# A change to a kernel

A Trainium2 kernel in raw Bass. Each change is traced through the code before it is run; then its result is given, and at the end why.

## The inputs

From the reference program:

~~~python
D_MODEL = 1024
BATCH = 1
SEQ = 256
DEPTH = 2
CHUNK = 64
HG_HEADS = 4
HG_DK = 128
HG_W = HG_HEADS * HG_DK
RET_HEADS = 4
RET_DK = 128
RET_DV = 256
RET_QK = RET_HEADS * RET_DK
RET_V = RET_HEADS * RET_DV
ML_HEADS = 4
ML_DK = 128
ML_DV = 256
ML_QK = ML_HEADS * ML_DK
ML_V = ML_HEADS * ML_DV
CONV_W = 4
D_FF = 4 * D_MODEL
EPS = 1e-6
GATE_CAP = 15.0
ROPE_BASE = 10000.0
N_EVEN = (DEPTH + 1) // 2
N_ODD = DEPTH // 2
EVEN_IN = 4 * HG_W + 2 * RET_QK + 2 * RET_V
EVEN_OUT = HG_W + RET_V
ODD_IN = 2 * ML_QK + 2 * ML_V + 2 * ML_HEADS
DEPTH_2 = 1
N_HEADS_ATTN = 8
HEAD_DIM = 64
ATTN_WIDTH = N_HEADS_ATTN * HEAD_DIM
MOBA_BLOCK = 256
MOBA_TOPK = 3
Q_CHUNK = 32
ROPE_THETA = 500000.0
ROT_DIM = HEAD_DIM // 4
CONV_WIDTH = 512
CONV_K = 3
N_BRANCH = 2
IN_COLS = 3 * ATTN_WIDTH + 3 * CONV_WIDTH + N_BRANCH * D_MODEL
N_GROUPS = 4
EXPERTS_PER_GROUP = 8
N_EXPERTS = N_GROUPS * EXPERTS_PER_GROUP
TOPK_IN_GROUP = 2
D_EXPERT = 512
MOE_BLOCK = 128
N_MOD = 6
def setup_inputs(seed=0):
    out = dict(first_inputs(seed))
    for name, value in second_inputs(seed + 1).items():
        if name != "x":
            out[name + "_2"] = value
    return out
def setup_inputs(seed=0):
    import zlib
    import numpy as np
    out = dict(_drawn_inputs(seed))
    spreads = {}
    factors = {'hg_lower_bound': 2.865,
     'od_conv_b': 6.742,
     'b_ada_2': 5.265,
     'g_norm1_2': 8.0,
     'g_norm2_2': 35.877,
     'g_q_2': 64.0,
     'g_k_2': 64.0,
     'conv_b_2': 64.0,
     'b_rg_2': 64.0,
     'b_re_2': 64.0,
     'w_pa_2': 3.709}
    for name, (base, spread) in spreads.items():
        noise = np.random.default_rng([zlib.crc32(name.encode()), seed]).standard_normal(out[name].shape)
        drawn = base * np.exp(spread * noise) if base else spread * noise
        out[name] = __import__('jax').numpy.asarray(drawn.astype(out[name].dtype))
    for name, factor in factors.items():
        out[name] = (out[name] * factor).astype(out[name].dtype)
    return out
~~~

## The kernel

This version passes the check below. Parts that the changes do not touch are left out, as marked.

~~~python
from contextlib import ExitStack
import numpy as np
import concourse.bass as bass
from concourse import mybir
F32 = mybir.dt.float32
ALU = mybir.AluOpType
ACT = mybir.ActivationFunctionType
AX = mybir.AxisListType
P = 128
T = 256
TT = T // P
D = 1024
# ... lines 13 to 15 left out
NB = 512
# ... lines 17 to 19 left out
QK = 128
AH, AD = 8, 64
NE, NG, EG, DE = 32, 4, 8, 512
# ... lines 23 to 27 left out
EV_IN, EV_OUT = 10, 3
MLP_B = 2 * (FF // NB)
OD_IN, OD_OUT = 6, 2
IN2, PA, PB, WO = 10, 1, 1, 2
B_EV_IN = 0
B_EV_OUT = B_EV_IN + EV_IN
B_MLP0 = B_EV_OUT + EV_OUT
B_OD_IN = B_MLP0 + MLP_B
B_OD_OUT = B_OD_IN + OD_IN
# ... lines 37 to 53 left out
C_STEP = C_PLACE + 64
C_KEEP = C_STEP + 8
M_LEV = 0
M_DEC = M_LEV + 8 * P
M_CS = M_DEC + 4 * 3 * P
M_END = M_CS + 4 * 64
R_G = 0
R_CW = 32
R_CB = 64
R_G1, R_G2 = 72, 80
R_CW2 = 88
R_CB2 = 100
R_C = 104
R_END = 112
PROJ_BLOCKS = ([B_EV_IN + b for b in range(EV_IN)] + [B_OD_IN + b for b in range(OD_IN)]
# ... lines 69 to 75 stand in the diff
MIX_OD = [(4, 0, 2048, 0), (6, 1, 2048, 0), (5, 0, 2560, 4), (7, 1, 2560, 4)]
Y_BLOCKS = [B_EV_OUT + EV_OUT - 1, B_OD_OUT + OD_OUT - 1]
NGRP = FF // NB
RELUS = 2 + 3 * (NGRP - 1)
ADA_PARTS = 2
AR_END = 14592
CAP = 32
GRP = 4
QUADS = NE // GRP
QB = 3 * GRP
MOE_BLOCKS = QUADS * QB
MOE_SLOTS = (10, 6, 7, 3, 1, 9, 5, 4, 2, 0, 8)
NSLOT = len(MOE_SLOTS)
def moe_block_slot(j):
    return MOE_SLOTS[j % NSLOT]
# ... lines 91 to 99 left out
def layer_phase(b):
    return (b >= B_MLP0) + (b >= B_OD_IN) + (b >= B_MLP1) + (b >= B_IN2)
def relus(l, g):
    return RELUS * l + 2 + 3 * g
def shape_constants():
# ... lines 105 to 127 left out
    mix[:, M_LEV:M_LEV + P] = s == t
    for n in range(7):
        m = 1 << n
        mix[:, M_LEV + (n + 1) * P:M_LEV + (n + 2) * P] = (
# ... lines 132 to 134 left out
        at = M_DEC + h * 3 * P
# ... lines 136 to 145 left out
def block_program(nc, A, out):
    ctx = ExitStack()
    with ctx:
        sems = {}
        def sem(name):
            if name not in sems:
                sems[name] = ctx.enter_context(nc.semaphore(name))
            return sems[name]
# ... lines 154 to 163 left out
        AR = sb("arena", P, AR_END)
# ... lines 165 to 177 left out
        PS = ctx.enter_context(nc.psum_tensor("PS", [P, 8, NB], F32))
        GB = PR[:, 0, 0:D]
        def ar(at, *shape):
            n = int(np.prod(shape))
            v = AR[:, at:at + n]
            if len(shape) == 1:
                return v
            names = "abcd"[:len(shape)]
            return v.rearrange(f"p ({' '.join(names)}) -> p {' '.join(names)}",
                               **{c: k for c, k in zip(names[:-1], shape[:-1])})
        K1 = 1024
        QT, KTT, BT = ar(0, 4, T), ar(K1, 4, T), ar(2 * K1, 4, T)
        EX = [ar((3 + i) * K1, K1) for i in range(2)]
        QS = [ar((5 + i) * K1, 4, T) for i in range(2)]
# ... lines 192 to 197 stand in the diff
        LB = ar(3 * K1, 3, 512)
        BO = ar(10 * K1, 512)
        LF = ar(5 * K1, 2, 512)
        RR = XN[:, :, :]
        RT = ar(0, 8, T)
        PT = ar(2 * K1, 4, 3 * P)
        HB = ar(4 * K1, 2 * K1)
        YT = ar(8 * K1, 12, T)
        CR = ar(11 * K1, 8 * (T + 3))
        CRv = CR.rearrange("p (a b) -> p a b", a=8)
        CT = ar(0, 8, T)
        HBW = ar(6 * K1, 4, 3 * P)
        GR = AR[0:4, 4 * K1:6 * K1].rearrange("p (a b) -> p a b", a=8)
        T2 = ar(0, 8, T)
# ... lines 212 to 225 left out
        AC = PRF[:, 2 * K1:5 * K1].rearrange("p (a b) -> p a b", a=ADA)
# ... lines 227 to 230 left out
        def product_sums(b):
            m = SEVEN.index(b)
# ... lines 233 to 241 left out
        def part_rows(b):
# ... lines 243 to 249 left out
            if b >= B_OD_IN:
# ... lines 251 to 275 left out
        def midb(ap, n):
            return ap.unsqueeze(1).to_broadcast([P, n, ap.shape[1]])
        def moe_slot(j):
# ... lines 279 to 287 left out
            if s == WSLOTS + 5:
                return AR[:, 2 * K1:2 * K1 + BW]
            at = AR_END - (WSLOTS + 4 - s) * BW
            return AR[:, at:at + BW]
# ... lines 292 to 318 left out
        def row_loads(queue, loads):
            for at, col, src in loads:
                queue.dma_start(ROWS[at:at + src.shape[0], col:col + P], src).then_inc(sem("rows_in"), 16)
# ... lines 322 to 336 left out
        def _(sp):
            def load(b, src):
# ... lines 339 to 341 left out
                sp.dma_start(W[:, s, :].rearrange("p (k n) -> p k n", n=src.shape[2]), src)\
# ... lines 343 to 347 left out
            def ld(name, dst, src):
                sp.dma_start(dst, src).then_inc(sem(name), 16)
# ... lines 350 to 352 left out
            def expert_load(j, at=slice(0, BW)):
                q, kind, x = j // QB, j % QB // GRP, j % GRP
                e = q * GRP + x
                src = (w1f[e * D:(e + 1) * D], w3f[e * D:(e + 1) * D], w2f[e * DE:(e + 1) * DE])[kind]
                sp.dma_start(moe_slot(j)[:, at], src.rearrange("(p k) n -> p (k n)", p=P)[:, at])\
                  .then_inc(sem(f"slot{moe_block_slot(j)}_full"), 16)
            for b in range(EV_IN):
# ... lines 360 to 362 left out
                elif b == 2:
                    row_loads(nc.sync, ROW_LOADS[1:])
                    ld("mix_in", MX, A["mix"])
                    ld("mix_in", CK[:, P:C_KEEP], A["keep"][:, P:C_KEEP])
# ... lines 367 to 370 left out
            def ada_load(l, i):
# ... lines 372 to 375 left out
                src = n_type(A["w_ada_2"][0], n // ADA_PARTS * NB)[:, k, :]
                sp.dma_start(AWH[i % len(AWH)], src).then_inc(sem(f"ada{i % len(AWH)}_full"), 16)
# ... lines 378 to 391 left out
            for b in range(OD_IN):
                load(B_OD_IN + b, n_type(A["od_w_in"][0], b * NB))
# ... lines 394 to 407 left out
            def last_load(x, half):
                e, at = NE - GRP + x, slice(half * NB, (half + 1) * NB)
                src = w2f[e * DE:(e + 1) * DE].rearrange("(p k) n -> p k n", p=P)
                dst = moe_slot(MOE_BLOCKS - GRP + x).rearrange("p (k n) -> p k n", k=4)
                sp.dma_start(dst[:, :, at], src[:, :, at]).then_inc(sem(f"last{half}_full"), 16)
# ... lines 413 to 435 left out
            sp.wait_ge(sem("part_sum"), len(SEVEN))
# ... lines 437 to 460 left out
        def _(pool):
# ... lines 462 to 475 left out
                                        ALU.add, ALU.add).then_inc(sem("mean_ready"), 1)
                pool.wait_ge(sem("mean_ready"), powers[0])
                nc.gpsimd.tensor_tensor(ST[:, at:at + 1], ST[:, at:at + 1], ST[:, 192:193], ALU.pow)\
                    .then_inc(sem("rstd_ready"), 1)
            def norm_powers(n):
                mean_power(0, None, "x_sq", 3 * n + 1)
                mean_power(1, 4, "x_sq", 3 * n + 3)
            def y_powers(r):
                mean_power(2, None, "y_sq", 3 * r + 1)
                mean_power(3, 5, "y_sq", 3 * r + 3)
            def gains(r, name, count):
                pool.wait_ge(sem(name), count)
                nc.gpsimd.dma_start(GB, A["norm_g"][r // 2, 1 + 2 * (r % 2)].partition_broadcast(P))\
                    .then_inc(sem("gain_in"), 16)
# ... lines 490 to 503 stand in the diff
            t1 = PR[:, 1, 0:512].rearrange("p (h d) -> p h d", h=8)
            t2 = PR[:, 1, 512:1024].rearrange("p (h d) -> p h d", h=8)
            steps = [0]
            def rope_step(out_, in0, in1, op):
                nc.gpsimd.tensor_tensor(out_, in0, in1, op).then_inc(sem("rope_step"), 1)
                steps[0] += 1
                pool.wait_ge(sem("rope_step"), steps[0])
            for tt in range(TT):
                cos = midb(MX[:, M_CS + tt * 64:M_CS + tt * 64 + 64], 8)
                sin = midb(MX[:, M_CS + 128 + tt * 64:M_CS + 128 + tt * 64 + 64], 8)
                x1, x2 = x[:, tt, :, 0, :], x[:, tt, :, 1, :]
                rope_step(t1, x1, cos, ALU.mult)
                rope_step(t2, x2, sin, ALU.mult)
                rope_step(r[:, tt, :, 0, :], t1, t2, ALU.subtract)
# ... lines 518 to 541 left out
        def _(pe):
# ... lines 543 to 564 left out
            def proj_block(b, norm=None):
                s, n = slot_of(b), proj_n[0]
                pe.wait_ge(sem(f"slot{s}_full"), fulls(b))
                if n >= 2:
                    pe.wait_ge(sem("proj_taken"), n - 1)
                for tt in range(TT):
                    if norm == 4:
                        pe.wait_ge(sem("hT_ready"), 16 + tt + 1)
                        pe.wait_ge(sem("hT_high"), tt + 1)
                    elif norm is not None:
                        pe.wait_ge(sem("hT_ready"), 4 * norm + 2 * tt + 2)
                    for k in range(KT):
                        last = mm(PS[:, 2 * (n % 2) + tt, :], HT[:, k, tt * P:(tt + 1) * P], wn(s)[:, k, :],
                                  start=(k == 0), stop=(k == KT - 1))
                last.then_inc(sem("block_used"), 1)
                proj_n[0] += 1
            def seven_block(b):
                s, n, m = slot_of(b), proj_n[0], SEVEN.index(b)
                w = wn(s)
                b11, t1, b21, b22 = w[:, 0:4, 0:T], w[:, 0:4, T:NB], w[:, 4:8, 0:T], w[:, 4:8, T:NB]
                t2, t3, t4 = product_sums(b)
                s1, s2, s3, s4 = row_sums(b)
                bank = 2 * (n % 2)
                x, z, y = PS[:, bank, 0:T], PS[:, bank + 1, 0:T], PS[:, bank + 1, T:NB]
                def product(at, lhs, rhs, first):
                    for k in range(4):
                        last = mm(at, lhs[:, k, :], rhs[:, k, :], start=(first and k == 0), stop=(k == 3),
                                  skip_group_check=not first)
                    return last
                pe.wait_ge(sem(f"slot{s}_full"), fulls(b))
                pe.wait_ge(sem("row_sums"), 1 + layer_phase(b))
                pe.wait_ge(sem("col_sums"), 2 * m + 1)
                pe.wait_ge(sem("proj_taken"), n - 1)
                product(x, HT[:, 0:4, 0:P], b11, True).then_inc(sem("proj_part"), 1)
                product(y, s1, t1, True).then_inc(sem("proj_part"), 1)
                pe.wait_ge(sem("part_read"), 4 * m + 1)
                product(x, s2, t2, False).then_inc(sem("proj_part"), 1)
                pe.wait_ge(sem("part_read"), 4 * m + 2)
                product(y, s4, b22, False)
                pe.wait_ge(sem("part_read"), 4 * m + 3)
                product(x, s3, t3, False).then_inc(sem("proj_part"), 1)
                product(z, HT[:, 4:8, 0:P], b21, True).then_inc(sem("proj_part"), 1)
                pe.wait_ge(sem("part_read"), 4 * m + 4)
                pe.wait_ge(sem("col_sums"), 2 * m + 2)
                product(x, HT[:, 4:8, P:T], t4, False).then_inc(sem("block_used"), 1)
                proj_n[0] += 1
# ... lines 611 to 656 left out
            proj_block(B_EV_IN, 0)
            seven_block(B_EV_IN + 1)
# ... lines 659 to 662 left out
            seven_block(B_EV_IN + 2)
# ... lines 664 to 669 left out
            nc.tensor.transpose(PS[:, 4, 0:R_END], ROWS[0:R_END, 0:P], IDN[0:R_END, 0:R_END])
            nc.tensor.transpose(PS[:, 5, 0:48], ROWS[0:48, P:2 * P], IDN[0:48, 0:48])\
                .then_inc(sem("cols_ready"), 1)
            seven_block(B_EV_IN + 3)
            pe.wait_ge(sem("mix_in"), 32)
            pe.wait_ge(sem("hg_lf"), 1)
            pe.wait_ge(sem("hg_kT"), 2)
            for tt in range(TT):
                for h in range(4):
                    last = mm(PS[:, 6 + tt, h * P:(h + 1) * P], LF[:, tt, h * P:(h + 1) * P],
                              CK[:, C_TRI:C_TRI + P], start=True, stop=True)
            last.then_inc(sem("hg_b_raw"), 1)
            def level(n):
                if n == 0:
                    pe.wait_ge(sem("hg_qT"), 2)
# ... lines 685 to 691 stand in the diff
                bank = 4 + 2 * (n % 2)
                if n == 8:
                    for h in range(4):
                        last = mm(PS[:, bank, h * P:(h + 1) * P], k[:, h, 0:P], q[:, h, P:T],
                                  start=True, stop=True)
                else:
                    for tt in range(TT):
                        for h in range(4):
                            last = mm(PS[:, bank + tt, h * P:(h + 1) * P], k[:, h, tt * P:(tt + 1) * P],
                                      q[:, h, tt * P:(tt + 1) * P], start=True, stop=True)
                last.then_inc(sem("hg_prod"), 1)
# ... lines 703 to 709 stand in the diff
                    level(n)
            seven_block(B_EV_IN + 8)
            pe.wait_ge(sem("hg_masked"), 8)
            pe.wait_ge(sem("hg_s01"), 1)
            for tt in range(TT):
                for h in range(4):
                    o = PS[:, 6 + tt, h * P:(h + 1) * P]
                    last = mm(o, SC[:, 4 * tt + h, :], PR[:, tt, 2 * NB + h * P:2 * NB + (h + 1) * P],
                              start=True, stop=(tt == 0))
                    if tt:
                        last = mm(o, S01[:, h, :], PR[:, 0, 2 * NB + h * P:2 * NB + (h + 1) * P],
                                  start=False, stop=True)
            last.then_inc(sem("mix_out"), 1)
            pe.wait_ge(sem("rope_done"), 1)
# ... lines 724 to 729 left out
            seven_block(B_EV_IN + 9)
# ... lines 731 to 741 left out
            def values(col, n, dens=None, tile0=None):
                pe.wait_ge(sem("score_p"), 4 * n)
                for tt in range(TT):
                    for h in range(4):
                        v = slice(col + h * RV_D, col + (h + 1) * RV_D)
                        o = PS[:, 4 + 2 * tt + h // 2, (h % 2) * RV_D:(h % 2 + 1) * RV_D]
                        parts = [(PT[:, h, 0:P], 0)] if tt == 0 else [(PT[:, h, P:2 * P], 0), (PT[:, h, 2 * P:3 * P], 1)]
                        for i, (left, st) in enumerate(parts):
                            last = mm(o, left, PR[:, st, v], start=(i == 0), stop=(i == len(parts) - 1))
                        if dens is not None:
                            for i, (left, st) in enumerate(parts):
                                last = mm(dens[:, tt, h:h + 1], left, ONE[:, 0:1],
                                          start=(i == 0), stop=(i == len(parts) - 1))
# ... lines 755 to 760 left out
            out_block(B_EV_OUT, YT, 0, True, False, tile1=[("proj_taken", EV_IN)])
# ... lines 762 to 765 left out
            def seven_up(l, g):
                b = MLP_BASES[l] + g
                s, m = slot_of(b), SEVEN.index(b)
# ... lines 769 to 785 left out
                pe.wait_ge(sem("col_sums"), 2 * m + 1)
# ... lines 787 to 795 left out
                pe.wait_ge(sem("col_sums"), 2 * m + 2)
# ... lines 797 to 843 left out
            proj_block(B_OD_IN, 2)
            seven_block(B_OD_IN + 1)
# ... lines 846 to 851 left out
            seven_block(B_OD_IN + 2)
            pe.wait_ge(sem("gates_taken"), 1)
            pe.wait_ge(sem("proj_taken"), EV_IN + 2)
# ... lines 855 to 858 left out
            seven_block(B_OD_IN + 3)
# ... lines 860 to 870 left out
            proj_block(B_OD_IN + 4)
            pe.wait_ge(sem("conv_done"), 1)
            scores(CT, (("wexp_in", 1),) * 4)
            pe.wait_ge(sem("proj_taken"), EV_IN + 5)
            values(1024, 2, dens=PS[:, 0:2, 0:4], tile0="mix_out")
            seven_block(B_OD_IN + 5)
            mixed_T(MIX_OD[:2], "od_y_half", (1, 2))
            pe.wait_ge(sem("mix_T"), 7)
            out_block(B_OD_OUT, YT, 0, True, False, tile1=[("mix_T", 8), ("proj_taken", EV_IN + OD_IN)])
# ... lines 880 to 886 left out
            E0 = EV_IN + OD_IN
            proj_block(B_IN2_AT[0], 4)
            for b in range(1, 4):
                seven_block(B_IN2_AT[b])
# ... lines 891 to 895 left out
            seven_block(B_IN2_AT[4])
# ... lines 897 to 907 left out
            seven_block(B_IN2_AT[5])
# ... lines 909 to 915 left out
            seven_block(B_IN2_AT[6])
# ... lines 917 to 928 left out
            seven_block(B_IN2_AT[7])
# ... lines 930 to 938 left out
            seven_block(B_IN2_AT[8])
            pe.wait_ge(sem("pa_taken"), 1)
            out_block(B_PB, YBT, 0, True, True, bank=4, mark=False)
            seven_block(B_IN2_AT[9])
# ... lines 943 to 1075 left out
        def _(act):
            a = nc.scalar.activation
            chain = [0]
            def link(ins):
                chain[0] += 1
                ins.then_inc(sem("act_step"), 1)
                act.wait_ge(sem("act_step"), chain[0])
            n_proj = [0]
            def evac(cols, func, scale=1.0):
                n = n_proj[0]
                act.wait_ge(sem("block_used"), PROJ_BLOCKS[n] + 1)
                src = PS[:, 2 * (n % 2):2 * (n % 2) + 2, :]
                a(PR[:, :, cols:cols + NB], src, func, scale=scale).then_inc(sem("proj_taken"), 1)
                n_proj[0] += 1
                act.wait_ge(sem("proj_taken"), n + 1)
# ... lines 1091 to 1094 left out
            def part(b, i):
                m, bank = SEVEN.index(b), part_bank(b)
                at = (0, 512, T, 768)[i]
                src = PS[:, bank + 1, T:NB] if i == 1 else PS[:, bank, 0:T]
                act.wait_ge(sem("proj_part"), 5 * m + i + 1)
                a(part_rows(b)[:, at:at + T], src, ACT.Copy).then_inc(sem("part_read"), 1)
            def parts(b):
                for i in range(4):
                    part(b, i)
            def finish(b, cols, func=ACT.Copy, scale=1.0):
                m, n = SEVEN.index(b), PROJ_BLOCKS.index(b)
                act.wait_ge(sem("part_sum"), m + 1)
                act.wait_ge(sem("block_used"), b + 1)
                last = a(PR[:, 1, cols:cols + T], PS[:, 2 * (n % 2), 0:T], func, scale=scale)
                if func != ACT.Copy or scale != 1.0:
                    top, low = PR[:, 0, cols:cols + NB], PR[:, 1, cols + T:cols + NB]
                    a(top, top, func, scale=scale)
                    last = a(low, low, func, scale=scale)
                last.then_inc(sem("proj_taken"), 1)
                n_proj[0] += 1
                act.wait_ge(sem("proj_taken"), n + 1)
# ... lines 1116 to 1133 left out
            evac(0, ACT.Silu)
            parts(B_EV_IN + 1)
            finish(B_EV_IN + 1, NB, ACT.Sigmoid)
            part(B_EV_IN + 2, 0)
            part(B_EV_IN + 2, 1)
            act.wait_ge(sem("hg_qT_raw"), 1)
            for tt in range(TT):
                a(QT[:, :, tt * P:(tt + 1) * P], PS[:, 4 + tt, :].rearrange("p (h t) -> p h t", h=4), ACT.Copy)\
                    .then_inc(sem("hg_qT"), 1)
            part(B_EV_IN + 2, 2)
            act.wait_ge(sem("hg_f"), 1)
            a(LF, PR[:, :, NB:2 * NB], ACT.Ln).then_inc(sem("hg_lf"), 1)
            part(B_EV_IN + 2, 3)
            part(B_EV_IN + 3, 0)
            part(B_EV_IN + 3, 1)
            finish(B_EV_IN + 2, 2 * NB)
            part(B_EV_IN + 3, 2)
            act.wait_ge(sem("cols_ready"), 2)
            link(a(GC[:, 8:R_END], PS[:, 4, 8:R_END], ACT.Copy))
            a(BC[:, :], PS[:, 5, 0:48], ACT.Copy).then_inc(sem("cols_taken"), 1)
            part(B_EV_IN + 3, 3)
            act.wait_ge(sem("hg_b_raw"), 1)
            for tt in range(TT):
                a(BT[:, :, tt * P:(tt + 1) * P], PS[:, 6 + tt, :].rearrange("p (h t) -> p h t", h=4), ACT.Copy)\
                    .then_inc(sem("hg_bT"), 1)
            finish(B_EV_IN + 3, 3 * NB, ACT.Silu)
            a(CS, GC[:, R_C:R_C + 8], ACT.Silu).then_inc(sem("c_silu"), 1)
            kinds = {4: (ACT.Copy, 1.0), 5: (ACT.Copy, QK ** -0.5), 6: (ACT.Copy, 1.0), 7: (ACT.Copy, 1.0)}
# ... lines 1162 to 1176 stand in the diff
                a(dst, src, ACT.Square).then_inc(sem(name), 1)
            squares(PS[:, 6:8, :], HB[:, 0:1024].rearrange("p (a b) -> p a b", a=2), "mix_out", 1, "mix_sq")
            for q in range(4):
                tt, half = q // 2, q % 2
                act.wait_ge(sem("ret_T_raw"), q + 1)
                a(RT[:, 4 * half:4 * half + 4, tt * P:(tt + 1) * P],
                  PS[:, 4 + half, :].rearrange("p (h t) -> p h t", h=4), ACT.Copy).then_inc(sem("ret_T"), 1)
            parts(B_EV_IN + 9)
            finish(B_EV_IN + 9, 9 * NB, ACT.Silu)
            def shifted_norm(n):
                for tt in range(TT):
                    act.wait_ge(sem("xT_ready"), 4 * n + 2 * tt + 2)
                    for k in range(4, KT):
                        last = a(HT[:, k, tt * P:(tt + 1) * P], PS[:, 5 + 2 * tt, (k - 4) * P:(k - 3) * P],
                                 ACT.Identity, bias=MC[:, 2 * (n - 4), k:k + 1], scale=GM[:, n - 4, k:k + 1])
# ... lines 1192 to 1202 left out
            def mlp(l, base):
# ... lines 1204 to 1207 left out
                def relu(dst, src):
                    a(dst, src, ACT.Relu).then_inc(sem("hid_relu"), 1)
# ... lines 1210 to 1216 left out
                for g in range(1, NGRP):
                    b = base + g
                    parts(b)
                    act.wait_ge(sem("block_used"), b + 1)
                    relu(HID[:, 4 * g:4 * g + 2, P:T], PS[:, part_bank(b), 0:T].rearrange("p (f t) -> p f t", f=2))
                    act.wait_ge(sem("part_sum"), SEVEN.index(b) + 1)
# ... lines 1223 to 1256 left out
            evac(0, ACT.Copy)
            parts(B_OD_IN + 1)
            finish(B_OD_IN + 1, NB)
# ... lines 1260 to 1268 left out
            parts(B_OD_IN + 2)
# ... lines 1270 to 1274 left out
            part(B_OD_IN + 3, 0)
            part(B_OD_IN + 3, 1)
            finish(B_OD_IN + 2, 2 * NB)
            act.wait_ge(sem("gate_dve"), 2)
            a(GR[:, 6, :], GR[:, 5, :], ACT.Exp, scale=-1.0).then_inc(sem("gates_done"), 1)
            part(B_OD_IN + 3, 2)
            part(B_OD_IN + 3, 3)
            finish(B_OD_IN + 3, 3 * NB)
# ... lines 1283 to 1286 left out
            evac(4 * NB, ACT.Sigmoid)
# ... lines 1288 to 1295 left out
            part(B_OD_IN + 5, 0)
            head_squares(1)
            for i in range(1, 4):
                part(B_OD_IN + 5, i)
            finish(B_OD_IN + 5, 5 * NB, ACT.Sigmoid)
# ... lines 1301 to 1306 left out
            evac(0, ACT.Copy)
            parts(IN[1])
            part(IN[2], 0)
            part(IN[2], 1)
            finish(IN[1], NB)
            for tt in range(TT):
                a(HB[:, tt * D:(tt + 1) * D], PR[:, tt, 0:D], ACT.Square).then_inc(sem("mix_sq"), 1)
            part(IN[2], 2)
            part(IN[2], 3)
            parts(IN[3])
            finish(IN[2], 2 * NB)
# ... lines 1318 to 1322 left out
            finish(IN[3], 3 * NB)
            parts(IN[4])
# ... lines 1325 to 1329 left out
            part(IN[5], 0)
            part(IN[5], 1)
            finish(IN[4], 4 * NB)
# ... lines 1333 to 1335 left out
            part(IN[5], 2)
# ... lines 1337 to 1340 left out
            part(IN[5], 3)
            for h in range(5, AH):
                logit_exps(h)
            finish(IN[5], 5 * NB)
# ... lines 1345 to 1348 left out
            parts(IN[6])
# ... lines 1350 to 1353 left out
            part(IN[7], 0)
            part(IN[7], 1)
            finish(IN[6], 6 * NB, ACT.Sigmoid)
            part(IN[7], 2)
            part(IN[7], 3)
# ... lines 1359 to 1366 left out
            finish(IN[7], 7 * NB, ACT.Sigmoid)
            for b in range(8, 10):
                parts(IN[b])
                finish(IN[b], b * NB, ACT.Sigmoid)
# ... lines 1371 to 1412 left out
        def _(dve):
            v = nc.vector
            chain = [0]
            def link(ins):
                chain[0] += 1
                ins.then_inc(sem("dve_step"), 1)
                dve.wait_ge(sem("dve_step"), chain[0])
            def tell(ins, name, value):
                ins.then_inc(sem(name), 1)
                dve.wait_ge(sem(name), value)
# ... lines 1423 to 1427 left out
            def norm(gain, shift=None):
# ... lines 1429 to 1435 left out
                for q in range(4):
                    tt, half = q // 2, q % 2
                    dst = HT[:, 4 * half:4 * half + 4, tt * P:(tt + 1) * P]
                    src = PS[:, 4 + q, :].rearrange("p (k t) -> p k t", k=4)
                    if shift is None:
                        dve.wait_ge(sem("xT_ready"), 4 * n + q + 1)
                        v.tensor_tensor(dst, src, colb(gain[:, 4 * half:4 * half + 4], P), ALU.mult)\
                            .then_inc(sem("hT_ready"), 1)
                    elif half == 0:
                        dve.wait_ge(sem("xT_ready"), 4 * n + q + 1)
                        for j in range(4):
                            k = 4 * half + j
                            last = v.tensor_scalar(dst[:, j, :], src[:, j, :], gain[:, k:k + 1], shift[:, k:k + 1],
# ... lines 1449 to 1451 left out
            def residual(r):
# ... lines 1453 to 1457 left out
                def added(tt, at, count):
                    tell(v.scalar_tensor_tensor(X[:, tt, at], XN[:, tt, at], ST[:, 2 + tt:3 + tt], X[:, tt, at],
# ... lines 1460 to 1483 left out
            def col_sums(b):
                m, s = SEVEN.index(b), slot_of(b)
                w = wn(s)
                b11, b12, b22 = w[:, 0:4, 0:T], w[:, 0:4, T:NB], w[:, 4:8, T:NB]
                t2, t3, _ = product_sums(b)
                dve.wait_ge(sem(f"slot{s}_full"), fulls(b))
                if m:
                    dve.wait_ge(sem("proj_part"), 5 * m - 4)
                link(v.tensor_tensor(t3, b22, b12, ALU.subtract))
                if m:
                    dve.wait_ge(sem("proj_part"), 5 * m - 2)
                link(v.tensor_tensor(t2, t3, b11, ALU.add))
                tell(v.tensor_tensor(b12, b12, b11, ALU.subtract), "col_sums", 2 * m + 1)
            def last_sum(b):
                m = SEVEN.index(b)
                t2, _, t4 = product_sums(b)
                if m:
                    dve.wait_ge(sem("proj_part"), 5 * m - 1)
                v.tensor_tensor(t4, wn(slot_of(b))[:, 4:8, 0:T], t2, ALU.subtract).then_inc(sem("col_sums"), 1)
            def part_sums(b, cols):
                m, n = SEVEN.index(b), PROJ_BLOCKS.index(b)
                c = part_rows(b)
                dve.wait_ge(sem("part_read"), 4 * m + 4)
                dve.wait_ge(sem("proj_part"), 5 * m + 5)
                link(v.tensor_tensor(PR[:, 0, cols:cols + NB], c[:, 0:NB], PS[:, 2 * (n % 2) + 1, :], ALU.add))
                tell(v.tensor_tensor(PR[:, 1, cols + T:cols + NB], c[:, NB:NB + T], c[:, NB + T:2 * NB], ALU.add),
                     "part_sum", m + 1)
# ... lines 1511 to 1518 left out
            def head_norm(src, sq, groups, width, g, gate, tmp, name, value, gate_at=None):
                v.tensor_reduce(ST[:, 16:16 + groups], sq, AX.X, ALU.add).then_inc(sem("sums_ready"), 1)
                rstd()
                link(v.tensor_tensor(tmp, src, colb(ST[:, 16:16 + groups], width), ALU.mult))
                link(v.tensor_tensor(tmp, tmp, midb(g, groups), ALU.mult))
# ... lines 1524 to 1526 left out
                for tt in range(TT):
                    tell(v.tensor_tensor(gate[tt], gate[tt], tmp[:, tt * half:(tt + 1) * half, :], ALU.mult),
# ... lines 1529 to 1535 left out
            tell(v.tensor_tensor(LB, LB, midb(BO, 3), ALU.subtract), "lb_shifted", 1)
            col_sums(B_EV_IN + 1)
            last_sum(B_EV_IN + 1)
# ... lines 1539 to 1542 left out
            link(v.tensor_tensor(BO, BO, LB[:, 0, :], ALU.mult))
            link(v.tensor_scalar(LB[:, 1, :], BO, -1.0, 1.0, ALU.mult, ALU.add))
            col_sums(B_EV_IN + 2)
            last_sum(B_EV_IN + 2)
            part_sums(B_EV_IN + 1, NB)
            dve.wait_ge(sem("proj_taken"), 2)
            F = PR[:, :, NB:2 * NB]
            link(v.tensor_tensor(F, F, midb(LB[:, 1, :], 2), ALU.mult))
            tell(v.tensor_tensor(F, F, midb(BO, 2), ALU.add), "hg_f", 1)
            col_sums(B_EV_IN + 3)
            last_sum(B_EV_IN + 3)
            part_sums(B_EV_IN + 2, 2 * NB)
            dve.wait_ge(sem("hg_fT_raw"), 1)
            for tt in range(TT):
                tell(v.tensor_scalar(KTT[:, :, tt * P:(tt + 1) * P],
# ... lines 1558 to 1570 stand in the diff
                    ev = ex.rearrange("p (n x m) -> p n x m", x=2, m=m)
                    groups = 1024 // (2 * m)
                    ref = bv[:, :, 0, m - 1:m].to_broadcast([P, groups, m])
                    if n == 7:
                        link(v.tensor_copy(ev[:, :, 1, :], bv[:, :, 1, :]))
                    else:
                        link(v.tensor_tensor(ev[:, :, 1, :], bv[:, :, 1, :], ref, ALU.subtract))
                    tell(v.tensor_tensor(ev[:, :, 0, :], ref, bv[:, :, 0, :], ALU.subtract), "hg_diff", n)
                else:
                    bv = BT.rearrange("p h (c m) -> p h c m", c=4)
                    ev = ex.rearrange("p (h c m) -> p h c m", h=4, c=4)
                    def end(c):
                        return bv[:, :, c, CH - 1:CH].to_broadcast([P, 4, CH])
                    link(v.tensor_copy(ev[:, :, 2, :], bv[:, :, 2, :]))
                    link(v.tensor_tensor(ev[:, :, 3, :], bv[:, :, 3, :], end(2), ALU.add))
                    link(v.tensor_tensor(ev[:, :, 1, :], end(1), bv[:, :, 1, :], ALU.subtract))
                    link(v.tensor_tensor(ev[:, :, 0, :], end(0), bv[:, :, 0, :], ALU.subtract))
                    tell(v.tensor_tensor(ev[:, :, 0, :], ev[:, :, 0, :], end(1), ALU.add), "hg_diff", n)
            def masked(n):
# ... lines 1590 to 1618 stand in the diff
            dve.wait_ge(sem("mix_sq"), 1)
            dve.wait_ge(sem("head_in"), 80)
            gate = [PR[:, tt, 1536:2048].rearrange("p (h d) -> p h d", h=4) for tt in range(TT)]
            dve.wait_ge(sem("proj_taken"), 4)
            head_norm(PS[:, 6:8, :].rearrange("p b (h d) -> p (b h) d", h=4),
                      HB[:, 0:1024].rearrange("p (g d) -> p g d", g=8), 8, HG_D, HN[:, 0:128], gate,
                      ar(6 * K1, 8, 128), "ev_y", 1)
            part_sums(B_EV_IN + 9, 9 * NB)
            for h in range(4):
                dve.wait_ge(sem("score_raw"), h + 1)
                tell(v.tensor_tensor(PT[:, h, :], PS[:, 4 + h, 0:3 * P],
                                     MX[:, M_DEC + h * 3 * P:M_DEC + (h + 1) * 3 * P], ALU.mult), "score_p", h + 1)
            dve.wait_ge(sem("mix_sq"), 2)
            gate = [PR[:, tt, 4096:5120].rearrange("p (h d) -> p h d", h=4) for tt in range(TT)]
            dve.wait_ge(sem("proj_taken"), 10)
# ... lines 1634 to 1659 left out
            def up_sums(l, g):
                b = MLP_BASES[l] + g
                m, c = SEVEN.index(b), part_rows(b).rearrange("p (f t) -> p f t", t=P)
# ... lines 1663 to 1666 left out
                tell(v.tensor_tensor(HID[:, 4 * g + 2:4 * g + 4, P:T], c[:, 4:6, :], c[:, 6:8, :], ALU.add),
                     "part_sum", m + 1)
            def ada_sums(l, i):
                buf, n = i % len(AWH), ADA * ADA_PARTS * l + i
                dve.wait_ge(sem(f"ada{buf}_full"), 16 * (ADA * ADA_PARTS // len(AWH) * l + i // len(AWH) + 1))
                acc, part = AC[:, i // ADA_PARTS, :], i % ADA_PARTS
                for k in range(KT // ADA_PARTS):
                    c = CS[:, part * (KT // ADA_PARTS) + k:part * (KT // ADA_PARTS) + k + 1]
                    if part == 0 and k == 0:
# ... lines 1676 to 1679 left out
            def mlp_rows(l, base):
# ... lines 1681 to 1689 left out
                tell(v.tensor_tensor(XN[:, 0, NB:D], XN[:, 0, NB:D], PS[:, 4, :], ALU.add), "y_rows", 3 * l + 1)
                dve.wait_ge(sem("y_part"), p0 + 6)
                link(v.tensor_tensor(YA1, YA1, PS[:, 5, :], ALU.add))
                tell(v.tensor_tensor(XN[:, 1, NB:D], YA1, PS[:, 3, :], ALU.add), "y_rows", 3 * l + 2)
                dve.wait_ge(sem("block_used"), base + MLP_B)
                tell(v.tensor_tensor(XN[:, 1, 0:NB], YA1, PS[:, 6, :], ALU.add), "y_rows", 3 * l + 3)
            def mlp(l, base):
# ... lines 1697 to 1699 left out
                col_sums(base + 1)
                last_sum(base + 1)
                for g in range(1, NGRP):
                    if g < NGRP - 1:
                        col_sums(base + g + 1)
                        last_sum(base + g + 1)
# ... lines 1706 to 1721 left out
            row_halves(B_OD_IN)
            col_sums(B_OD_IN + 1)
            last_sum(B_OD_IN + 1)
            dve.wait_ge(sem("gate_in"), 48)
            tell(v.tensor_scalar(G4[:, 2:4], G4[:, 0:2], 1.0 / GCAP, None, ALU.mult), "gate_dve", 1)
            link(v.memset(CRv[:, :, 0:3], 0.0))
            col_sums(B_OD_IN + 2)
            last_sum(B_OD_IN + 2)
            part_sums(B_OD_IN + 1, NB)
# ... lines 1731 to 1735 left out
            tell(v.tensor_tensor(GR[:, 5, :], GR[:, 1, :], GR[:, 4, :], ALU.add), "gate_dve", 2)
            col_sums(B_OD_IN + 3)
            last_sum(B_OD_IN + 3)
            part_sums(B_OD_IN + 2, 2 * NB)
# ... lines 1740 to 1750 left out
            part_sums(B_OD_IN + 3, 3 * NB)
# ... lines 1752 to 1761 left out
            for at in (0, T):
                link(v.tensor_tensor(HBW[:, :, at:at + P], HBW[:, :, at:at + P],
                                     midb(CK[:, C_CAU:C_CAU + P], 4), ALU.mult))
            for h in range(4):
                dve.wait_ge(sem("score_raw"), 4 + h + 1)
                tell(v.scalar_tensor_tensor(PT[:, h, :], PS[:, 4 + h, 0:3 * P], QK ** -0.5, HBW[:, h, :],
                                            ALU.mult, ALU.mult), "score_p", 4 + h + 1)
            col_sums(B_OD_IN + 5)
            last_sum(B_OD_IN + 5)
            tile = [HB[:, tt * D:(tt + 1) * D] for tt in range(TT)]
            for tt in range(TT):
# ... lines 1773 to 1780 left out
                tell(v.tensor_tensor(tile[tt].rearrange("p (g d) -> p g d", g=4),
                                     PS[:, 4 + 2 * tt:6 + 2 * tt, :].rearrange("p b (h d) -> p (b h) d", h=2),
                                     colb(den, RV_D), ALU.mult), "ml_o", tt + 1)
            for tt in range(TT):
# ... lines 1785 to 1787 left out
                link(v.tensor_tensor(heads, heads, midb(HN[:, 384:640], 4), ALU.mult))
            for half in range(2):
                if half:
                    part_sums(B_OD_IN + 5, 5 * NB)
                dve.wait_ge(sem("proj_taken"), EV_IN + 5 + half)
                for tt in range(TT):
                    gate = PR[:, tt, 2048 + half * NB:2560 + half * NB]
                    tell(v.tensor_tensor(gate, gate, tile[tt][:, half * NB:(half + 1) * NB], ALU.mult),
# ... lines 1796 to 1807 left out
            for b in range(1, 3):
                col_sums(IN[b])
                last_sum(IN[b])
            part_sums(IN[1], NB)
# ... lines 1812 to 1816 left out
            col_sums(IN[3])
            rstd()
            for tt in range(TT):
                if tt:
                    last_sum(IN[3])
                    part_sums(IN[2], 2 * NB)
# ... lines 1823 to 1825 left out
                for i in range(2):
                    link(v.tensor_tensor(qk[:, 8 * i:8 * i + 8, :], qk[:, 8 * i:8 * i + 8, :],
                                         midb(HN[:, 640 + 64 * i:704 + 64 * i], 8), ALU.mult))
                cos = midb(CK[:, C_CS2 + tt * 8:C_CS2 + tt * 8 + 8], 16)
                sin = midb(CK[:, C_CS2 + 16 + tt * 8:C_CS2 + 24 + tt * 8], 16)
# ... lines 1831 to 1839 left out
            E0 = EV_IN + OD_IN
            col_sums(IN[4])
            last_sum(IN[4])
            part_sums(IN[3], 3 * NB)
            col_sums(IN[5])
            last_sum(IN[5])
            part_sums(IN[4], 4 * NB)
            for h in range(AH):
                dve.wait_ge(sem("at_s_raw"), h + 1)
                tell(v.tensor_tensor(AS[:, h, :], PS[:, 4 + h % 4, 0:3 * P], CK[:, C_NEG:C_NEG + 3 * P], ALU.add),
                     "at_s", h + 1)
                if h % 4 == 3:
# ... lines 1852 to 1855 left out
                    tell(v.tensor_scalar(top, top, -(AD ** -0.5), None, ALU.mult), "at_max", h // 4 + 1)
            col_sums(IN[6])
            last_sum(IN[6])
            part_sums(IN[5], 5 * NB)
            dve.wait_ge(sem("proj_taken"), E0 + 6)
            link(v.memset(UTv[:, :, 0:2], 0.0))
            tell(v.tensor_tensor(PR[:, :, 1536:2048], PR[:, :, 1536:2048], PR[:, :, 2560:3072], ALU.mult),
# ... lines 1863 to 1865 left out
            col_sums(IN[7])
            last_sum(IN[7])
            part_sums(IN[6], 6 * NB)
            dve.wait_ge(sem("mix_out"), 5)
            tell(v.tensor_tensor(YA.rearrange("p t (h d) -> p (t h) d", h=AH),
                                 PS[:, 6:8, :].rearrange("p b (h d) -> p (b h) d", h=AH),
                                 colb(ST[:, 48:64], AD), ALU.mult), "ya_ready", 1)
            col_sums(IN[8])
            last_sum(IN[8])
            part_sums(IN[7], 7 * NB)
# ... lines 1876 to 1893 left out
            col_sums(IN[9])
            last_sum(IN[9])
            part_sums(IN[8], 8 * NB)
            dve.wait_ge(sem("block_used"), B_PB + 1)
            for half in range(2):
                if half:
                    part_sums(IN[9], 9 * NB)
# ... lines 1901 to 1903 left out
                tell(v.tensor_tensor(ga[half], ga[half], gb[half], ALU.add), "merged", half + 1)
            def gated_residual(pieces):
                for i, (tt, at, name, count) in enumerate(pieces):
# ... lines 1907 to 1909 left out
                    tell(v.tensor_tensor(X[:, tt, at], X[:, tt, at], XN[:, tt, at], ALU.add), "x_new", 13 + i)
# ... lines 1911 to 1919 left out
            link(v.tensor_tensor(L, PS[:, 4, 0:128].rearrange("p (t n) -> p t n", t=2)[:, :, 0:NG + NE],
                                 midb(RB[:, :], TT), ALU.add))
# ... lines 1922 to 1930 left out
            def first_max(x, width, mx, hot):
                link(v.tensor_reduce(mx, x, AX.X, ALU.max))
                link(v.tensor_tensor(hot, x, colb(mx, width), ALU.is_equal))
                link(v.tensor_tensor(hot, hot, midb(CK[:, C_FIRST:C_FIRST + width], TT), ALU.mult))
# ... lines 1935 to 1938 left out
            tell(v.tensor_tensor(ST[:, 72:80].rearrange("p (t g) -> p t g", t=TT), gl, colb(ST[:, 64:66], NG),
                                 ALU.subtract), "r_rows", 1)
            sel = st(64, TT, EG, NG)
            for tt in range(TT):
                link(v.tensor_tensor(sel[:, tt, :, :], el[:, tt, :, :].rearrange("p g e -> p e g"),
                                     midb(hg[:, tt, :], EG), ALU.mult))
# ... lines 1945 to 1950 left out
            tell(v.tensor_tensor(ST[:, 96:98], ST[:, 68:70], ST[:, 66:68], ALU.subtract), "r_rows", 2)
            link(v.tensor_tensor(st(384, TT, EG), h1, h2, ALU.add))
            for tt in range(TT):
                link(v.tensor_tensor(SEL[:, tt, :].rearrange("p (g e) -> p g e", g=NG), colb(hg[:, tt, :], EG),
                                     midb(st(384, TT, EG)[:, tt, :], NG), ALU.mult))
# ... lines 1956 to 1978 left out
            for tt in range(TT):
                link(v.tensor_tensor(CWC[:, tt, :].rearrange("p (g e) -> p g e", g=NG), colb(hg[:, tt, :], EG),
                                     midb(h1[:, tt, :], NG), ALU.mult))
# ... lines 1982 to 2031 left out
def kernel(**inputs):
# ... lines 2033 to 2040 left out
    for name, a in arrays.items():
        A[name[3:]] = nc.dram_tensor(name, a.shape, F32, kind="ExternalInput").ap()
# ... lines 2043 to 2046 left out
~~~

## The check

Each version is built for the chip and then run in the instruction-level simulator with its race detector on. The run must end, and the outputs must be finite and agree with the reference within bounds. A version can fail by a data race, a semaphore race, a deadlock, NaN or inf, wrong values, a read of memory that it has not written, or a refusal by the build. The simulator fills memory that was never written with NaN and refuses most reads of bytes that still belong to an earlier tile.

## Change 1, to the kernel above

~~~diff
--- before.py
+++ after.py
@@ -69,7 +69,7 @@
                + B_IN2_AT)
 MLP_BASES = (B_MLP0, B_MLP1)
 UPS = [[base + g for g in range(1, FF // NB)] for base in MLP_BASES]
-SEVEN = ([B_EV_IN + b for b in (1, 2, 3, 8, 9)] + UPS[0] + [B_OD_IN + b for b in (1, 2, 3, 5)]
+SEVEN = ([B_EV_IN + b for b in range(1, EV_IN)] + UPS[0] + [B_OD_IN + b for b in (1, 2, 3, 5)]
          + UPS[1] + B_IN2_AT[1:])
 SUM_BUFS = ((0, 2, 3), (3, 0, 2), (2, 3, 0))
 MIX_EV = [(6, 0, 1536, 0), (7, 1, 1536, 0), (4, 0, 4096, 4), (5, 0, 4608, 8), (6, 1, 4096, 4), (7, 1, 4608, 8)]
@@ -192,6 +192,11 @@
         KS = [ar((7 + i) * K1, 4, T) for i in range(2)]
         SC = ar(9 * K1, 8, P)
         TMP = ar(10 * K1, K1)
+        def level_half(v, n, side):
+            if n == 8:
+                return v[:, :, side * P:(side + 1) * P]
+            m = 1 << (n - 1)
+            return v.rearrange("p h (n x m) -> p (h n) x m", x=2, m=m)[:, :, side, :]
         ROWS = ar(9 * K1, 2 * P)
         S01 = ar(11 * K1, 4, P)
         MX = ar(11 * K1 + 512, M_END)
@@ -490,14 +495,7 @@
             nc.gpsimd.memset(ST[:, 192:224], -0.5).then_inc(sem("half_ready"), 1)
             pool.wait_ge(sem("half_ready"), 1)
             norm_powers(0)
-            pool.wait_ge(sem("hg_kT"), 2)
-            pool.wait_ge(sem("mix_in"), 32)
-            for n in range(8):
-                pool.wait_ge(sem("hg_exp"), n + 1)
-                if n >= 2:
-                    pool.wait_ge(sem("hg_prod"), n)
-                nc.gpsimd.tensor_tensor(KS[n % 2], KTT, EX[n % 2].rearrange("p (a b) -> p a b", a=4),
-                                        ALU.mult).then_inc(sem("hg_ks"), 1)
+            nc.gpsimd.memset(AR[:, 6 * K1:9 * K1], 0.0).then_inc(sem("half_ready"), 1)
             pool.wait_ge(sem("proj_taken"), 6)
             x = PR[:, :, 2048:3072].rearrange("p t (h x d) -> p t h x d", x=2, d=64)
             r = RR.rearrange("p t (h x d) -> p t h x d", x=2, d=64)
@@ -685,7 +683,6 @@
                     q, k = QT, KTT
                 else:
                     pe.wait_ge(sem("hg_qs"), n)
-                    pe.wait_ge(sem("hg_ks"), n)
                     q, k = QS[(n - 1) % 2], KS[(n - 1) % 2]
                 if n >= 2:
                     pe.wait_ge(sem("hg_masked"), n - 1)
@@ -703,7 +700,7 @@
             pe.wait_ge(sem("cols_taken"), 2)
             level(0)
             for b, levels in ((4, (1, 2)), (5, (3, 4)), (6, (5, 6)), (7, (7, 8))):
-                proj_block(B_EV_IN + b)
+                seven_block(B_EV_IN + b)
                 if b == 4:
                     pe.wait_ge(sem("hg_bT"), 2)
                 for n in levels:
@@ -1162,15 +1159,32 @@
             def level_exp(n):
                 act.wait_ge(sem("hg_diff"), n)
                 a(EX[(n - 1) % 2], EX[(n - 1) % 2], ACT.Exp).then_inc(sem("hg_exp"), 1)
-            def even_evac(b):
-                evac(b * NB, *kinds[b])
-            for levels, b in (((1, 2, 3, 4), 4), ((5, 6), 5), ((7, 8), 6), ((), 7)):
-                for n in levels:
-                    level_exp(n)
-                even_evac(b)
+            for b, levels in ((4, (1, 2, 3, 4)), (5, (5, 6)), (6, (7, 8)), (7, ())):
+                at = B_EV_IN + b
+                if b > 4:
+                    part(at, 0)
+                    part(at, 1)
+                    finish(at - 1, (b - 1) * NB, *kinds[b - 1])
+                    part(at, 2)
+                    for n in levels:
+                        level_exp(n)
+                    part(at, 3)
+                else:
+                    level_exp(1)
+                    part(at, 0)
+                    level_exp(2)
+                    part(at, 1)
+                    part(at, 2)
+                    level_exp(3)
+                    part(at, 3)
+                    level_exp(4)
+            part(B_EV_IN + 8, 0)
+            part(B_EV_IN + 8, 1)
+            finish(B_EV_IN + 7, 7 * NB, *kinds[7])
             act.wait_ge(sem("hg_prod"), 9)
             a(S01, PS[:, 4, :].rearrange("p (h t) -> p h t", h=4), ACT.Copy).then_inc(sem("hg_s01"), 1)
-            parts(B_EV_IN + 8)
+            part(B_EV_IN + 8, 2)
+            part(B_EV_IN + 8, 3)
             finish(B_EV_IN + 8, 8 * NB, ACT.Silu)
             def squares(src, dst, wait, v, name):
                 act.wait_ge(sem(wait), v)
@@ -1558,13 +1572,13 @@
                                      PS[:, 6 + tt, :].rearrange("p (h t) -> p h t", h=4),
                                      -1.0, 1.0, ALU.mult, ALU.add), "hg_kT", tt + 1)
             part_sums(B_EV_IN + 3, 3 * NB)
+            col_sums(B_EV_IN + 4)
+            last_sum(B_EV_IN + 4)
             dve.wait_ge(sem("hg_bT"), 2)
             dve.wait_ge(sem("hg_qT"), 2)
             dve.wait_ge(sem("mix_in"), 32)
             def diffs(n):
                 ex = EX[(n - 1) % 2]
-                if n >= 3:
-                    dve.wait_ge(sem("hg_ks"), n - 2)
                 if n <= 7:
                     m = 1 << (n - 1)
                     bv = BT.rearrange("p h (n x m) -> p (h n) x m", x=2, m=m)
@@ -1590,29 +1604,47 @@
                 dve.wait_ge(sem("hg_prod"), n + 1)
                 bank = 4 + 2 * (n % 2)
                 src = PS[:, bank:bank + 2, :].rearrange("p b (h t) -> p (b h) t", h=4)
-                mask = midb(MX[:, M_LEV + n * P:M_LEV + (n + 1) * P], 8)
                 if n == 0:
+                    mask = midb(MX[:, M_LEV:M_LEV + P], 8)
                     tell(v.tensor_tensor(SC, src, mask, ALU.mult), "hg_masked", 1)
                 else:
-                    t = TMP.rearrange("p (g t) -> p g t", g=8)
-                    link(v.tensor_tensor(t, src, mask, ALU.mult))
-                    tell(v.tensor_tensor(SC, SC, t, ALU.add), "hg_masked", n + 1)
+                    mask = midb(MX[:, M_LEV + n * P:M_LEV + (n + 1) * P].bitcast(mybir.dt.uint32), 8)
+                    tell(v.copy_predicated(SC, mask, src), "hg_masked", n + 1)
+            def level_rows(n):
+                i = (n - 1) % 2
+                ex = EX[i].rearrange("p (a b) -> p a b", a=4)
+                dve.wait_ge(sem("hg_exp"), n)
+                if n >= 3:
+                    dve.wait_ge(sem("hg_prod"), n - 1)
+                link(v.tensor_tensor(level_half(KS[i], n, 0), level_half(KTT, n, 0), level_half(ex, n, 0), ALU.mult))
+                tell(v.tensor_tensor(level_half(QS[i], n, 1), level_half(QT, n, 1), level_half(ex, n, 1), ALU.mult),
+                     "hg_qs", n)
+            def next_sums(b):
+                col_sums(B_EV_IN + b)
+                last_sum(B_EV_IN + b)
             diffs(1)
             diffs(2)
             masked(0)
-            for n in range(1, 9):
-                dve.wait_ge(sem("hg_exp"), n)
-                if n >= 3:
-                    dve.wait_ge(sem("hg_prod"), n - 1)
-                tell(v.tensor_tensor(QS[(n - 1) % 2], QT, EX[(n - 1) % 2].rearrange("p (a b) -> p a b", a=4),
-                                     ALU.mult), "hg_qs", n)
-                if n + 2 <= 8:
-                    diffs(n + 2)
-                if n == 8:
-                    col_sums(B_EV_IN + 8)
-                    last_sum(B_EV_IN + 8)
-                if n >= 2:
-                    masked(n - 1)
+            dve.wait_ge(sem("half_ready"), 2)
+            level_rows(1)
+            diffs(3)
+            level_rows(2)
+            diffs(4)
+            next_sums(5)
+            part_sums(B_EV_IN + 4, 4 * NB)
+            for b in (5, 6, 7):
+                n = 2 * b - 9
+                masked(n)
+                masked(n + 1)
+                level_rows(n + 2)
+                if n + 4 <= 8:
+                    diffs(n + 4)
+                level_rows(n + 3)
+                if n + 5 <= 8:
+                    diffs(n + 5)
+                next_sums(b + 1)
+                part_sums(B_EV_IN + b, b * NB)
+            masked(7)
             col_sums(B_EV_IN + 9)
             last_sum(B_EV_IN + 9)
             part_sums(B_EV_IN + 8, 8 * NB)
~~~

### Trace

1. Hunks in order.
- `SEVEN` gains blocks 4 to 7, so blocks 1..9 have m = 0..8 and every later m rises by 4.
- `level_half` is new: a lower or upper half-group view of [P,4,256].
- Pool: the eight `KS` products and the waits on `hg_kT`, `mix_in`, `hg_exp`, `hg_prod` go. A memset of AR[6K1:9K1] with a second `half_ready` arrives.
- PE: the `hg_ks` wait goes, and `seven_block` replaces `proj_block` for 4..7.
- ACT: exps are interleaved with parts and finishes, and `part(8,0)` and `part(8,1)` precede the S01 copy.
- DVE: sums for block 4 move ahead, the `hg_ks` wait leaves `diffs`, `masked` uses `copy_predicated`, and `level_rows` writes half of KS and half of QS.

2. Does half a KS and half a QS suffice? The product at [s,t] takes k column s and q column t. Level n's mask, with m = 1<<(n-1), is expected to pick s in the lower and t in the upper half of one group; its formula is only partly printed. `level_half(KS[i], n, 0)` and `level_half(QS[i], n, 1)` supply exactly those columns. For n=1 the view is [P,512,1], for n=7 [P,8,64], and n=8 returns columns 0:128 or 128:256. Level 8's matmul reads `k[:, h, 0:P]` and `q[:, h, P:T]`, which is all freshly written. The rearrange is the one `diffs` applies to BT.

3. Who writes the other halves before PE reads them? QS[0] is 5K1..6K1, QS[1] 6K1..7K1, KS 7K1..9K1. The memset covers 6K1..9K1 only. Is QS[0] unwritten? `LF = ar(5 * K1, 2, 512)` is exactly 5K1..6K1, filled whole by `a(LF, ..., ACT.Ln)`, so its bytes are written and finite for f above 0. The write of QS[0] in `level_rows(1)` follows `hg_bT` >= 2, which follows `hg_b_raw`, the last LF read. `dve.wait_ge(sem("half_ready"), 2)` precedes `level_rows(1)`, so the memset is also ordered. Later trips leave stale finite values outside the mask.

4. Does the memset race with an earlier user of 6K1..9K1? The printed early buffers include LB (3K1..4.5K1), LF, ROWS (9K1 on) and BO (10K1), none inside. The address of `part_rows` in this phase is left out, so that remains an open risk.

5. `half_ready`: Pool waits for 1 before issuing the memset, so 2 can only be reached by the memset. No printed wait is ambiguous.

6. Pool now reads `MX[:, M_CS...]` without its own `mix_in` wait. Is that read ordered after the load? Pool waits `proj_taken` >= 6. Six is blocks 0..5, and the sixth comes from `finish(5)`, which waits `part_sum` >= 5. That comes from DVE `part_sums(5)`, later in DVE order than `dve.wait_ge(sem("mix_in"), 32)`. The chain holds. The rope temporaries PR[:,1,0:1024] are the old q and f columns; q was consumed through `hg_qT`, f through LF and the `hg_kT` transposes, all before DVE reached `diffs(1)`. The same chain covers them.

7. Is `copy_predicated` equal to multiply-and-add? Level 0 writes all of SC as src times `s == t`. Later levels overwrite where the uint32 view of the mask is nonzero; 1.0 is nonzero bits and 0.0 is zero. Masks of distinct levels are disjoint by group structure, so overwriting equals adding. One input is PSUM, mask and output are SBUF; the PSUM page allows a single PSUM tensor input. All start at partition 0. Shapes are [P,8,128] for all three. The bits of 132..134 that build the mask are left out. Garbage outside the mask is now discarded rather than multiplied by zero.

8. KS and QS reuse: `level_rows(n)` for n >= 3 waits `hg_prod` >= n-1, meaning levels 0..n-2 are done, and level n-2 is the last reader of that pair. PE waits only `hg_qs`; KS is written with `link`, which DVE waits on before issuing the QS write, so `hg_qs` n covers both. EX: `diffs(3)` follows the `tell` of `level_rows(1)`, and DVE is now EX's sole reader after the exp, so dropping `hg_ks` is sound.

9. Deadlock, first trip. DVE does sums(4) with `proj_part` 11, 13, 14 from block 3; then diffs 1, 2, masked(0) on level 0, issued before `seven_block(4)`. ACT: exp1, part(4,0), exp2, parts 1 and 2, exp3, part 3, exp4. exp3 needs diffs(3), after level_rows(1), after exp1. exp4 needs diffs(4), after exp2. DVE sums(5) need `proj_part` 16, 18, 19; 19 needs `part_read` 15, which is part(4,2), before exp3. `part_sums(4)` needs `part_read` 16 and `proj_part` 20. No cycle.

10. Middle trip, b=6 (n=3). PE ran levels 3 and 4 with `hg_qs` 3, 4 and `hg_masked` 2, 3, giving `hg_prod` 4, 5. DVE masked(3), masked(4), level_rows(5) on exp5, diffs(7), level_rows(6), diffs(8), then sums(7) with `proj_part` 26, 28, 29 from block 6. Block 6's 29 needs `part_read` 23, part(6,2), which ACT does before exp7. `finish(5)` needs `part_sum` 5, given in the previous trip. `seven_block(6)` needs `proj_taken` 5, from finish(4).

11. Last trip, b=7 (n=5). masked 5 and 6 on `hg_prod` 6, 7; level_rows 7, 8; sums(8) on 31, 33, 34; part_sums(7). PE levels 7, 8 need `hg_masked` 6 and 7, both given. `hg_prod` 9 precedes `seven_block(8)`, so ACT's wait after part(8,1) and finish(7) is already met. `seven_block(8)` needs `proj_taken` 7, which finish(6) gives. masked(7) on `hg_prod` 8 gives `hg_masked` 8, which PE awaits after block 8. All counts meet.

12. PSUM. Seven blocks alternate banks 0-1 and 2-3; block b+2 waits `proj_taken` b+1, which stands behind `finish(b)` and `part_sums(b)`. Levels use 4..7; level 8 in bank 4 waits masked(6), while masked(7) reads banks 6 and 7 and S01 reads bank 4. The PSUM page makes same-bank access by two engines an error; here every pair is separated.

13. Part rows: part(b+1,0) precedes `part_sums(b)`'s completion, as for blocks 2 and 3 already; part(b+2,0) follows finish(b). Two alternating buffers suffice. Shifting m by 4 keeps parity and rotates `SUM_BUFS` by one. The exact mapping in lines 233..249 is left out, so nothing is concluded from it.

14. Weighing. No printed line gives a fault. The riskiest new access is the PE read of unwritten QS/KS halves, closed by LF for QS[0] and by `half_ready` >= 2 for the rest. What remains is the unseen home of `part_rows` and the sum buffers beside the level buffers and the memset; that would surface as a race. The forecast is a pass.

Verdict before the run: it passes the check (chance of passing: 76 in 100).

### Result

The version passed the check. It also gave the right result on a Trainium2 chip.

## Why change 1 passed

A near version read memory that it had not written, or went out of bounds:

~~~text
RuntimeError: Attempt to read data for sbuf tensor arena (id: 10) accessed memory that's partially uninitialized
~~~

From that version to this one:

~~~diff
--- before.py
+++ after.py
@@ -496,4 +496,5 @@
             pool.wait_ge(sem("half_ready"), 1)
             norm_powers(0)
+            nc.gpsimd.memset(AR[:, 6 * K1:9 * K1], 0.0).then_inc(sem("half_ready"), 1)
             pool.wait_ge(sem("proj_taken"), 6)
             x = PR[:, :, 2048:3072].rearrange("p t (h x d) -> p t h x d", x=2, d=64)
@@ -1625,4 +1626,5 @@
             diffs(2)
             masked(0)
+            dve.wait_ge(sem("half_ready"), 2)
             level_rows(1)
             diffs(3)
~~~

`level_rows` writes only half the columns of each operand: `level_half(KS[i], n, 0)` and `level_half(QS[i], n, 1)`. For levels 1 to 7, `level` still gives the PE both whole 128-column tiles. At n = 1 the lower half of `KS[0]`, at 7K1 to 8K1, is alternate columns, so the others need an earlier writer.

The near version lacks only the Pool memset of `AR[:, 6 * K1:9 * K1]` and `dve.wait_ge(sem("half_ready"), 2)`. It stops on an arena read that is "partially uninitialized". The message names no instruction; the level 1 matmul on `KS[0]` is the likely one, since its columns were half written.

In this version the memset fills `QS[1]` and both `KS` buffers. `QS[0]` at 5K1 to 6K1 is filled whole by the `LF` write. The DVE wait puts the memset before `level_rows(1)`, so it cannot erase a product, and PE follows through `hg_qs`. What the wait alone prevents was not run.

The filler values do not reach `SC`: `v.copy_predicated(SC, mask, src)` copies only where the mask is nonzero. Level 8 reads exactly the halves written. The rule that every byte the matmul reads must have a writer comes from the check's text and the message.

The trace in hindsight. The forecast was right. Step 3 decided it: it asked who writes the untouched halves and closed that with `LF`, which the near version also has, and with the memset and the wait for `half_ready` 2, the very lines missing from the near version. Step 1 is false in "sums for block 4 move ahead": `col_sums(B_EV_IN + 4)` and `last_sum(B_EV_IN + 4)` are new, since block 4 was a `proj_block`. The recounted semaphore values in steps 9 to 11 hold.

Step 13's "Two alternating buffers suffice" was a guess, as `part_rows` is left out; steps 4 and 14 left its place open. Step 2's masks, step 7's disjointness and part of step 6's ordering also rest on left-out lines. The pass with the race detector settles those doubts for the simulator; the chip run adds a right result.

To carry over. When a product is cut to half of a buffer's columns but the matmul still reads whole tiles, find for each buffer who first writes the other half, and which wait orders that write before the half-writes and the read.
